# A change to a kernel

A Trainium2 kernel in raw Bass. Each change is traced through the code before it is run; then its result is given, and at the end why.

## The inputs

From the reference program:

~~~python
D_MODEL = 1024
BATCH = 1
SEQ = 256
DEPTH = 1
N_META = 16
GDN_HEADS = 8
GDN_DK = 128
GDN_DV = 128
CONV_WIDTH = 4
CHUNK = 64
ATT_HEADS = 8
ATT_KV_HEADS = 2
ATT_HD = 128
ATT_GROUP = ATT_HEADS // ATT_KV_HEADS
IDX_HEADS = 8
IDX_HD = 64
TOPK_MAX = 256
Q_BLOCK = 128
ROPE_THETA = 10000.0
D_FF = 4 * D_MODEL
EPS = 1e-6
GDN_QK_W = GDN_HEADS * GDN_DK
GDN_V_W = GDN_HEADS * GDN_DV
ATT_Q_W = ATT_HEADS * ATT_HD
ATT_KV_W = ATT_KV_HEADS * ATT_HD
SPLITS = (GDN_QK_W, GDN_QK_W, GDN_V_W, GDN_V_W, GDN_HEADS, GDN_HEADS,
          ATT_Q_W, ATT_KV_W, ATT_KV_W, IDX_HEADS * IDX_HD, IDX_HD, IDX_HEADS,
          D_MODEL, D_MODEL)
N_IN = sum(SPLITS)
DEPTH_2 = 2
HEAD_DIM = 64
MIX_HEADS = 12
MIX_WIDTH = MIX_HEADS * HEAD_DIM
MEM_HEADS = 4
MEM_WIDTH = MEM_HEADS * HEAD_DIM
MEM_LEN = 256
CONV_WIDTH_2 = 3
ROPE_DIM = HEAD_DIM // 4
ROPE_THETA_2 = 500000.0
MOBA_BLOCK = 256
MOBA_TOPK = 3
MOBA_Q_CHUNK = 16
D_FF_2 = 2816
N_EXPERTS = 8
TOP_K = 2
LN_EPS = 1e-5
def setup_inputs(seed=0):
    out = dict(first_inputs(seed))
    for name, value in second_inputs(seed + 1).items():
        if name != "x":
            out[name + "_2"] = value
    return out
def setup_inputs(seed=0):
    import zlib
    import numpy as np
    out = dict(_drawn_inputs(seed))
    spreads = {}
    factors = {'post_mlp_norm': 2.806}
    for name, (base, spread) in spreads.items():
        noise = np.random.default_rng([zlib.crc32(name.encode()), seed]).standard_normal(out[name].shape)
        drawn = base * np.exp(spread * noise) if base else spread * noise
        out[name] = jnp.asarray(drawn.astype(out[name].dtype))
    for name, factor in factors.items():
        out[name] = (out[name] * factor).astype(out[name].dtype)
    return out
~~~

## The kernel

This version passes the check below. Parts that the changes do not touch are left out, as marked.

~~~python
from contextlib import ExitStack
import numpy as np
import concourse.bass as bass
from concourse import mybir
F32 = mybir.dt.float32
F32R = mybir.dt.float32r
I32 = mybir.dt.int32
U32 = mybir.dt.uint32
ALU = mybir.AluOpType
ACT = mybir.ActivationFunctionType
AX = mybir.AxisListType.X
P = 128
NM = 16
SEQ = 256
# ... lines 15 to 84 left out
        self.now, self.passed, self.cast, self.last, self.tallied = None, {}, {}, None, None
    def stage(self, name):
        self.now = f"{self.name}_{name}"
    def did(self, *events):
        n = self.counts.total[self.now] = self.counts.total.get(self.now, 0) + 1
        self.last = (self.now, n)
        for ev in events:
            self.counts.value[ev] = (self.now, n)
        return self.sem(self.now), 1
# ... lines 94 to 100 left out
    def wait_ge(self, *events):
        for ev in events:
            name, n = self.counts.value.get(ev, (None, 0)) if isinstance(self.e, Idle) else self.counts.value[ev]
            if n > self.passed.get(name, 0):
                self.passed[name] = n
                self.e.wait_ge(self.sem(name), n)
# ... lines 107 to 113 left out
        self.turn, self.held, self.at, self.kept = 0, {}, {}, []
    def take(self, q, *key, keep=False):
        b = self.turn
        while b in self.kept:
            b = (b + 1) % len(self.banks)
        if keep:
            self.kept.append(b)
        self.turn = (b + 1) % len(self.banks)
        if b in self.held:
            q.wait_ge(*self.read.get(self.held[b], {}))
        self.held[b] = key
        self.at[key] = b
        return self.banks[b]
# ... lines 127 to 130 left out
    def drop(self, key, *events):
        for ev in events:
            self.read.setdefault(key, {})[ev] = True
class Pair:
    def __init__(self, hi, lo):
        self.hi, self.lo = hi, lo
class Weights:
    def __init__(self, tag):
        self.tag, self.blocks, self.at, self.slot, self.before = tag, [], {}, [], []
    def add(self, name, parts, shape):
        self.at[name] = len(self.blocks)
        self.blocks.append((parts, shape))
# ... lines 143 to 149 left out
def program(nc, A, cst, out):
    off, ncst = layout()
    ctx = ExitStack()
    with ctx:
# ... lines 154 to 171 left out
        bank = [ctx.enter_context(nc.psum_tensor(f"bank{i}", [P, 512], F32)) for i in range(8)]
        counts = Counts()
        plays, banks = emit(A, cst, out, sem, counts, off, arena, arena_r, ring, ring_r, hi_ring, C, vec, sm, posi, ix, flag, bank)
# ... lines 175 to 197 left out
def emit(A, cst, out, sem, counts, off, arena, arena_r, ring, ring_r, hi_ring, C, vec, sm, posi, ix, flag, bank):
# ... lines 199 to 224 left out
    B = Banks([b[:, :] for b in bank])
# ... lines 226 to 228 left out
    def source(w, k0, nk, c0, gw):
        return w[k0 * P:(k0 + nk) * P, c0:c0 + gw].rearrange("(k p) n -> p k n", p=P)
    def whole(v):
        return v
    W, WO = Weights("w"), Weights("o")
    win = A["w_in"][0]
# ... lines 235 to 245 stand in the diff
            up, down = A["w_gu_moe_2"][0, x], A["w_down_moe_2"][0, x]
            for j, (c0, n, nk) in enumerate(UPS):
                for side in range(2):
                    for k0 in range(0, 8, nk):
# ... lines 250 to 255 left out
    W.add(("ik", 0), [(lambda v: v[:, :, 0:64], source(win, 0, 8, C_IN["ik"], 64)),
                      (lambda v: v[:, :, 64:128], source(win, 0, 8, C_IN["ik"], 64))], (8, P))
    weigh("ak", win, C_IN["ak"], 256)
    weigh("av", win, C_IN["av"], 256)
    for name in ("aq", "gate_a", "gate_b"):
# ... lines 261 to 286 stand in the diff
    W.place(first_expert, NRAW, [NRAW, NRAW + 1] + [(first_expert + j) % NRAW for j in range(NRAW)])
    WO.place(0, NRAW, list(range(NBIG)))
    def halves(i, of):
        k, n = of.blocks[i][1]
        a, b = of.slot[i] * BLK, (i % NHI) * BLK
        return Pair(shaped(hi_ring[:, b:b + k * n], (k, n)), shaped(ring_r[:, a:a + k * n], (k, n)))
    def sp_blocks(q, of):
        for i, (parts, (k, n)) in enumerate(of.blocks):
            a = of.slot[i] * BLK
            slot = shaped(ring[:, a:a + k * n], (k, n))
            if of.before[i] is not None:
                q.wait_ge(("used", of.tag, of.before[i]))
# ... lines 299 to 303 left out
    def act_high(q, upto, of=None):
        of = of or W
        for i in range(q.cast.get(of.tag, 0), min(upto, len(of.blocks) - 1) + 1):
            m = int(np.prod(of.blocks[i][1]))
            a, b = of.slot[i] * BLK, (i % NHI) * BLK
            q.wait_ge(("in", of.tag, i))
            if i >= NHI:
                q.wait_ge(("used", of.tag, i - NHI))
            q.e.copy(hi_ring[:, b:b + m], ring[:, a:a + m]).then_inc(*q.did(("hi", of.tag, i)))
            q.cast[of.tag] = i + 1
    POOL_LOW = [W.at["aq", r] for r in range(1, 4)]
    def dve_low(q, upto, of=None):
        of = of or W
        for i in range(q.cast.get(of.tag, 0), min(upto, len(of.blocks) - 1) + 1):
            m = int(np.prod(of.blocks[i][1]))
            a, b = of.slot[i] * BLK, (i % NHI) * BLK
            q.cast[of.tag] = i + 1
            if of is W and i in POOL_LOW:
                continue
            q.wait_ge(("hi", of.tag, i))
            q.e.tensor_tensor(ring_r[:, a:a + m], ring[:, a:a + m], hi_ring[:, b:b + m].bitcast(F32), ALU.subtract).then_inc(*q.did(("lo", of.tag, i)))
# ... lines 325 to 328 left out
        q.e.tensor_tensor(ring_r[:, a:a + m], ring[:, a:a + m], hi_ring[:, b:b + m].bitcast(F32), ALU.subtract).then_inc(*q.did(("lo", W.tag, i)))
    def mm3(q, ps, a, b, first, last):
        q.e.matmul(ps, a[0], b[0], start=first, stop=False)
        q.e.matmul(ps, a[0], b[1], start=False, stop=False)
        return q.e.matmul(ps, a[1], b[0], start=False, stop=last)
    def pe_tiles(q, name, g, tile, x, x0, n, ready, j0=None):
# ... lines 335 to 337 left out
        for m in range(many):
# ... lines 339 to 341 left out
            for k in range(8):
                q.wait_ge(*ready(k))
                t = mm3(q, ps[:, 0:n], (w.hi[:, k, m * P:(m + 1) * P], w.lo[:, k, m * P:(m + 1) * P]),
                        (x.hi[:, k, x0:x0 + n], x.lo[:, k, x0:x0 + n]), k == 0, k == 7)
            t.then_inc(*q.did(("ps", tile, j), *([("used", W.tag, i)] if m == many - 1 else [])))
            yield j
    def pe_linear(q, name, g, tile, x, x0, n, ready, after=None):
# ... lines 349 to 351 left out
    def pe_opening(q, parts, x, x0, n, ready):
# ... lines 353 to 358 left out
                tiles.append((B.take(q, tile, 2 * g + m), w, m, [("ps", tile, 2 * g + m)] + ([("used", W.tag, i)] if m else [])))
        for k in range(8):
            q.wait_ge(*ready(k))
            for ps, w, m, ends in tiles:
                t = mm3(q, ps[:, 0:n], (w.hi[:, k, m * P:(m + 1) * P], w.lo[:, k, m * P:(m + 1) * P]),
# ... lines 364 to 389 stand in the diff
        q.wait_ge(("lo", W.tag, i))
        ps = B.take(q, tile, 2 * g + c)
        for k in range(8):
            q.wait_ge(*ready(k))
            t = mm3(q, ps[:, 0:256], (x.hi[:, k, c * P:(c + 1) * P], x.lo[:, k, c * P:(c + 1) * P]), (w.hi[:, k, :], w.lo[:, k, :]), k == 0, k == 7)
        t.then_inc(*q.did(("ps", tile, 2 * g + c), *([("used", W.tag, i)] if c else [])))
    def act_root_ahead(q):
        q.e.activation(idle1, one1, ACT.Sqrt).then_inc(*q.did())
# ... lines 398 to 414 left out
    for key, n in VECTORS:
# ... lines 416 to 425 left out
    blocks, first_blocks = at(19456, 16, 16), at(19712, 16, 16)
# ... lines 427 to 448 left out
    mg, xin2 = pair_at(13056, 8, SEQ), at(17152, 2, 1024)
    mix, n2, mix_gain = at(6528, 2, 1024), at(8576, 2, 1024), at(19200, 1024)
    mix_junk, x2_junk, qx2 = at(10624, 256), at(10880, 512), [at(11648 + SEQ * j, SEQ) for j in range(4)]
    mix_sq, x2_sq, r_mix, r_x2 = at(12672, 2, 4), at(12680, 2, 2), at(12684, 2), at(12686, 2)
    u_, dn = pair_at(2048, 32, SEQ), at(18432, 2, 1024)
    ut = [at(20480 + SEQ * j, SEQ) for j in range(4)]
    dn_gain, dn_junk, dn_sq, r_dn = at(22016, 1024), at(21504, 256), at(23040, 2, 4), at(23048, 2)
    xr, xv = at(0, 2, 1024), at(2048, 2, 1024)
# ... lines 457 to 463 left out
    mix2 = pair_at(6656, 8, SEQ)
# ... lines 465 to 472 left out
    gg = pair_at(6656, 22, SEQ)
# ... lines 474 to 488 left out
    alpha = float(4 ** 0.25)
# ... lines 490 to 509 left out
        ps = B.take(q, "small", 0, keep=True)
# ... lines 511 to 545 left out
        q.e.scalar_tensor_tensor(out=squares[1], in0=xin[:, 1, :], scalar=1.0, in1=xin[:, 1, :], op0=ALU.mult, op1=ALU.mult, accum_out=ss[:, 1:2]).then_inc(*q.did(("sums", 1)))
# ... lines 547 to 557 left out
        q.e.tensor_tensor(wsmall.lo, wsm, wsmall.hi.bitcast(F32), ALU.subtract).then_inc(*q.did(("lo", "small")))
# ... lines 559 to 580 left out
        ps = B.take(q, "rep")
# ... lines 582 to 584 left out
        ps = B.take(q, "cum")
# ... lines 586 to 618 left out
            q.e.tensor_tensor(aT[0:n, 8 * c:8 * c + 8], ps[0:n, 8:16], dtb[0:n, :], ALU.add).then_inc(*q.did(("at", c)))
# ... lines 620 to 673 left out
        ps = B.take(q, "decay", g[0])
# ... lines 675 to 678 left out
        ps, gl = B("decay", g[0]), slice(g[0], g[-1] + 1)
# ... lines 680 to 686 left out
        ps = B("decay", g[0])
# ... lines 688 to 702 left out
        ps = B.take(q, "beta", g[0])
# ... lines 704 to 712 left out
        dst, w0, c0 = chan[name]
# ... lines 714 to 720 left out
        dst, _, c0 = chan[name]
# ... lines 722 to 724 left out
        dst, w0, c0 = chan[name]
# ... lines 726 to 770 left out
        ps = B.take(q, "kT", g[0])
# ... lines 772 to 774 left out
        ps = B.take(q, "kk", g[0])
# ... lines 776 to 785 left out
            q.e.scalar_tensor_tensor(out=AT[:, m, :], in0=B("kk", g[0])[:, x * P:(x + 1) * P], scalar=rk[:, m:m + 1], in1=AT[:, m, :], op0=ALU.mult, op1=ALU.mult).then_inc(*q.did(("AT", g[0])))
# ... lines 787 to 793 left out
        ps = B.take(q, "vT", g[0])
# ... lines 795 to 804 left out
        ps = B.take(q, "qk", g[0])
# ... lines 806 to 960 left out
        q.e.tensor_tensor(blocks, blocks, first_blocks, ALU.add).then_inc(*q.did(("blocks",)))
# ... lines 962 to 990 left out
        ps = B.take(q, "D0", g[0])
# ... lines 992 to 1003 left out
        ps = B.take(q, "my", b)
# ... lines 1005 to 1011 left out
        ps = B.take(q, "mDT", b)
# ... lines 1013 to 1037 left out
        ps = B.take(q, "vn16")
# ... lines 1039 to 1092 left out
        ps = B.take(q, "y", i)
# ... lines 1094 to 1099 left out
        ps = B.take(q, "DT", i)
# ... lines 1101 to 1268 left out
        ps = B.take(q, "osum")
# ... lines 1270 to 1299 left out
        two = slice(2 * r, 2 * r + 2)
# ... lines 1301 to 1303 left out
        ps = B.take(q, "rope", *tile)
        q.wait_ge(*events)
        q.e.matmul(ps[:, 0:n], rot, d, start=True, stop=True).then_inc(*q.did(("ps", "rope", *tile)))
    def pool_rope(q, tile, d, cosn):
        q.wait_ge(("ps", "rope", *tile))
# ... lines 1309 to 1311 left out
        q.wait_ge(("ps", "rope", *tile), *free)
# ... lines 1313 to 1326 left out
        for c, (k0, n) in enumerate(((0, NM), (NM, P), (NM + P, P))):
# ... lines 1328 to 1357 left out
    def act_raw(q, name, j, dst, scale=1.0):
# ... lines 1359 to 1377 left out
        for c, (k0, n) in enumerate(((0, NM), (NM, P), (NM + P, P))):
# ... lines 1379 to 1392 left out
        nk = NM + P * (qt + 1)
# ... lines 1394 to 1570 left out
        for name, dst in GATED:
# ... lines 1572 to 1575 left out
        for name, dst in GATED:
# ... lines 1577 to 1586 left out
        for name, dst in GATED:
# ... lines 1588 to 1591 left out
    def act_sigmoids(q):
        for name, dst in GATED:
            q.wait_ge((name, 7))
            q.e.activation(dst, dst, ACT.Sigmoid).then_inc(*q.did(("sig", name)))
# ... lines 1596 to 1633 left out
    def sp_x_again(q):
        q.wait_all("dsa")
        q.e.dma_start(xin2, A["x"][0].rearrange("(a p) d -> p a d", p=P)).then_inc(*q.landed("in_x2", ("in", "x2")))
        sp_gain(q, "wo", "post_mix_norm", mix_gain)
    def act_keep(q, name, j, dst):
        q.wait_ge(("ps", name, j))
        q.e.copy(dst[:, j, :], B(name, j)[:, 0:SEQ]).then_inc(*q.did((name, j)))
        B.drop((name, j), (name, j))
    def dve_keep(q, name, j, dst):
        q.wait_ge(("ps", name, j))
        q.e.tensor_copy(dst[:, j, :], B(name, j)[:, 0:SEQ]).then_inc(*q.did((name, j)))
        B.drop((name, j), (name, j))
    def sp_memory(q):
        q.wait_ge(("ps", "wa", 7))
        q.e.dma_start(memin, A["mem_2"][0].rearrange("(a p) d -> p a d", p=P)).then_inc(*q.landed("in_mem", ("in", "mem")))
# ... lines 1649 to 1666 left out
    def dve_memory(q, layer):
        for c in range(2):
# ... lines 1669 to 1697 stand in the diff
            for hf in range(2):
# ... lines 1699 to 1709 left out
    def dve_weighed(q, ln, bufs, ks, gain, offset=None):
        for k in list(ks) + [ks[-1] + 1]:
# ... lines 1712 to 1721 left out
            if k - 1 in ks:
# ... lines 1723 to 1739 stand in the diff
        q.wait_ge(("rowroot", name, c))
        q.e.reciprocal(root[:, c:c + 1], root[:, c:c + 1]).then_inc(*q.did(("rowinv", name, c)))
        q.wait_ge(("rowinv", name, c))
    def dve_rows_normed(q, name, c, src, sums, root, more, event):
        dve_row_sum(q, name, c, sums, root)
        dve_row_inverse(q, name, c, root)
        q.wait_ge(("rowg", name, 3, c))
        for hf in range(2):
            part = slice(512 * hf, 512 * hf + 512)
            q.e.scalar_tensor_tensor(out=xr[:, c, part], in0=src[:, c, part], scalar=root[:, c:c + 1], in1=more[:, c, part], op0=ALU.mult, op1=ALU.add).then_inc(*q.did((*event, c, hf)))
    def sp_gain(q, name, key, dst):
# ... lines 1751 to 1760 stand in the diff
        pe_memory(q, 0, "v")
        pe_norm(q, "x2", n2)
        pe_memory(q, 1, "k")
# ... lines 1764 to 1782 stand in the diff
                q.e.activation(x2_junk, xr[:, c, 512 * hf:512 * hf + 512], ACT.Square, accum_out=x2_sq[:, c, hf:hf + 1]).then_inc(*q.did(("x2sq", c, hf)))
# ... lines 1784 to 1788 left out
        act_high(q, W.at[("mv", 1), 0])
        act_weighed(q, "x2", qx2, range(8))
# ... lines 1791 to 1809 stand in the diff
        for c in range(2):
            dve_row_inverse(q, "x2", c, r_x2)
            for hf in range(2):
                part = slice(512 * hf, 512 * hf + 512)
                q.e.tensor_scalar(n2[:, c, part], xr[:, c, part], r_x2[:, c:c + 1], None, ALU.mult).then_inc(*q.did(("z", "x2", c, hf)))
# ... lines 1815 to 1820 left out
    def pool_mix(q):
# ... lines 1822 to 1824 left out
        q.mark("mix")
# ... lines 1826 to 1832 stand in the diff
        for r in range(16):
            act_high(q, W.at["mlp_up", r] + 2)
            if r == 0:
                q.wait_all("mix")
            for j in (2 * r, 2 * r + 1):
# ... lines 1838 to 1841 left out
                B.drop(("mlp_up", j), ("relu", j))
# ... lines 1843 to 1861 stand in the diff
    def dve_mlp(q):
        for r in range(16):
            dve_low(q, W.at["mlp_up", r] + 2)
            for j in (2 * r, 2 * r + 1):
                q.wait_ge(("relu", j))
                q.e.tensor_tensor(ut[j % 4], ut[j % 4], ut[j % 4], ALU.mult).then_inc(*q.did(("usq", j)))
# ... lines 1868 to 1887 stand in the diff
        q.mark("mlp")
    def pool_mlp(q):
        q.mark("mlp")
    def dve_angles(q):
# ... lines 1892 to 1899 left out
        for big in (4096.0, 1.0):
            rest, parts = two_pi * big, []
            for bits in (8, 8):
                sc = 2.0 ** (bits - 1 - np.floor(np.log2(rest)))
                part = float(np.floor(rest * sc) / sc)
# ... lines 1905 to 1913 left out
            for part in parts:
                q.wait_ge(("ang", n[0]))
                q.e.scalar_tensor_tensor(out=ang, in0=kf, scalar=-part, in1=ang, op0=ALU.mult, op1=ALU.add).then_inc(*step())
# ... lines 1917 to 1923 left out
    def act_norm_roots(q, ln):
        act_root_ahead(q)
        for c in range(2):
            q.wait_ge(("mv", ln, c), ("eps",))
# ... lines 1928 to 1936 stand in the diff
        q.wait_ge(("moments", ln, 3, c))
# ... lines 1938 to 1940 left out
        q.wait_ge(("inv", ln, c))
# ... lines 1942 to 1951 stand in the diff
        q.e.tensor_tensor(xr[:, c, :], xv[:, c, :], gains[:, 0, :], ALU.mult).then_inc(*q.did(("y0", ln, c)))
        yield
        q.wait_ge(("y0", ln, c))
        q.e.tensor_tensor(xr[:, c, :], xr[:, c, :], gains[:, 1, :], ALU.add).then_inc(*q.did(("y", ln, c)))
# ... lines 1956 to 1959 left out
    def sp_gains(q, ln, names, li, *free):
        q.wait_ge(*free)
        for y, key in enumerate(names):
            r = vrows[key] + 8 * li
            q.e.dma_start(gains[:, y, :], A["vectors"][r:r + 8, :].rearrange("a (o b) -> o (a b)", o=1).to_broadcast([P, 1024])).then_inc(*q.landed("in_gains", ("in", "gains", ln)))
# ... lines 1965 to 2015 left out
    def act_pairs(q, H):
        nm, N = H.name, len(H.items)
        for i in range(N + 6):
            if i < N:
# ... lines 2020 to 2024 left out
                for e in range(2):
                    part = slice(e * nj * P, (e + 1) * nj * P)
                    q.e.activation(pb[:, part], ps[:, part], ACT.Exp, bias=H.top[i % 4][:, e:e + 1]).then_inc(*q.did(("exp", nm, i)))
# ... lines 2028 to 2040 left out
    def dve_pairs(q, H):
        nm, N = H.name, len(H.items)
        for i in range(N + 6):
            if i < N:
# ... lines 2045 to 2047 left out
                if u["causal"]:
                    last = ps[:, :, (nj - 1) * P:nj * P]
                    q.e.tensor_tensor(last, last, bc(cc("CB", P, 2 * P), 2), ALU.add).then_inc(*q.did(("masked", nm, i)))
# ... lines 2051 to 2066 left out
            if 0 <= i - 5 < N and (i - 5) % 2:
                u, qt = H.get(i - 5)[0:2]
                n, k, part = (i - 5) // 2, u["k2"], slice(qt * P, (qt + 1) * P)
# ... lines 2070 to 2075 left out
    def finish(pairs):
        for _ in pairs:
            pass
    def paired(nm, k):
        return [("mix2", nm, k - k % 2, qt) for qt in range(2)]
# ... lines 2081 to 2083 left out
    mem0 = Pairs("mem0", memory_pairs(0), 17452)
    def x3(k):
        return [("x", "x3", k - k % 2)]
    def pe_layer0(q):
        pe_opening(q, [("uc", r, "uc") for r in range(2)], X, 0, SEQ, x3)
        pe_linear(q, "uc", 2, "uc", X, 0, SEQ, x3)
        for r in range(3):
            pe_linear(q, "uh", r, "uh", X, 0, SEQ, x3)
        pe_linear(q, ("qm", 0), 0, ("qm", 0), X, 0, SEQ, x3)
# ... lines 2093 to 2099 stand in the diff
        act_raw(q, name, j, dst[:, j, :], 0.125)
    def act_layer0(q):
# ... lines 2102 to 2111 left out
        pairs = act_pairs(q, mem0)
        for r in range(3):
            act_high(q, W.at["ub", r] + 2)
# ... lines 2115 to 2122 stand in the diff
    def dve_layer0(q):
        for r in range(3):
            dve_low(q, W.at["uc", r] + 2)
# ... lines 2126 to 2141 left out
        for r in range(3):
            dve_low(q, W.at["ub", r] + 2)
            for j in (2 * r, 2 * r + 1):
                q.wait_ge(("ps", "ub", j), ("ztap", j, 2))
                q.e.tensor_tensor(uc[:, j, :], B("ub", j)[:, 0:SEQ], uc[:, j, :], ALU.mult).then_inc(*q.did(("ub", j)))
                B.drop(("ub", j), ("ub", j))
                if j:
# ... lines 2149 to 2157 stand in the diff
        q.wait_all("mlp")
        q.e.memset(zp[:, :, 0:2], 0.0).then_inc(*q.did(("zp0",)))
        q.mark("layer0")
    def pe_dense(q):
        pe_opening(q, [("dg", 0, "dg"), ("du", 0, "du")], X, 0, SEQ, lambda k: [("x", "a0", k)])
# ... lines 2163 to 2169 stand in the diff
        for j in range(11):
            act_high(q, W.at["dg", j] + 2)
            if j == 0:
                q.wait_all("layer0")
            for f in (2 * j, 2 * j + 1):
                q.wait_ge(("ps", "dg", f))
                if f >= 4:
                    q.wait_ge(("gg", f - 4))
                q.e.activation(gtmp[f % 4], B("dg", f)[:, 0:SEQ], ACT.Silu).then_inc(*q.did(("dsilu", f)))
                B.drop(("dg", f), ("dsilu", f))
# ... lines 2180 to 2188 stand in the diff
    def dve_dense(q):
        rest = dve_both_weighed(q, "a0")
        for j in range(11):
            dve_low(q, W.at["dg", j] + 2)
            dve_low(q, W.at["du", j] + 2)
            for f in (2 * j, 2 * j + 1):
# ... lines 2195 to 2197 left out
                if f:
                    dve_split(q, gg.hi[:, f - 1, :], gg.lo[:, f - 1, :], gtmp[(f - 1) % 4], ("gghi", f - 1), ("gg", f - 1))
# ... lines 2200 to 2209 stand in the diff
        q.mark("dense")
    ROPE_K = [(("kx", j), kx[:, j, :]) for j in range(6)]
    ROPE_Q = [(("qx", j), qx[:, j, :]) for j in range(6)]
    moba = Pairs("moba", memory_pairs(1) + [
# ... lines 2214 to 2217 left out
    def pe_layer1(q):
# ... lines 2219 to 2230 left out
        pe_linear(q, ("qm", 1), 0, ("qm", 1), X, 0, SEQ, xb0)
        q.mark("tokens")
# ... lines 2233 to 2239 stand in the diff
        for r in range(3):
            act_high(q, W.at["kx", r] + 2)
# ... lines 2242 to 2251 left out
                act_scaled(q, "qx", j, qx)
        act_high(q, W.at[("qm", 1), 0] + 2)
# ... lines 2254 to 2261 stand in the diff
            q.e.activation(yT[:, k, :], turned_part("a1", k), ACT.Identity, bias=vcol("ln1_b_2", 8 + k), scale=vcol("ln1_g_2", 8 + k)).then_inc(*q.did(("yT", "a1", k)))
            B.drop(("turned", "a1", k - k % 2), ("yT", "a1", k))
# ... lines 2264 to 2271 left out
    def dve_layer1(q):
# ... lines 2273 to 2293 left out
        dve_low(q, W.at[("qm", 1), 0] + 2)
        next(rest)
# ... lines 2296 to 2304 stand in the diff
    def pool_layer1(q):
# ... lines 2306 to 2315 left out
    def pe_router(q):
        q.wait_ge(("in", "router"))
        two = [B.take(q, "logits", c) for c in range(2)]
# ... lines 2319 to 2331 left out
        ps = B.take(q, "count")
        q.e.matmul(ps[:, 0:8], ones, sel[:, 0, :], start=True, stop=False)
        q.e.matmul(ps[:, 0:8], ones, sel[:, 1, :], start=False, stop=True).then_inc(*q.did(("ps", "count")))
    def act_router(q):
# ... lines 2336 to 2340 left out
        for c in range(2):
            q.e.activation(acc[:, c, :], xr[:, c, :], ACT.Copy, scale=alpha).then_inc(*q.did(("acc", "w", c, 0, -1), ("acc", "w", c, 1, -1)))
# ... lines 2343 to 2448 left out
        ps = R.banks.take(q, R.tag, "turn", x, f)
# ... lines 2450 to 2459 left out
    def pe_up(q, R, x):
        y0 = P * (x % 2)
        for j, (c0, n, nk) in enumerate(UPS):
            for side in range(2):
                ps = R.banks.take(q, R.tag, "up", x, j, side)
                for k0 in range(0, 8, nk):
# ... lines 2466 to 2471 left out
                    ends = [("ps", R.tag, "up", x, j, side), ("upped", R.tag, x)] if k == 7 else []
# ... lines 2473 to 2476 left out
        for j, (c0, n, nk) in enumerate(UPS):
# ... lines 2478 to 2487 left out
        for j, (c0, n, nk) in enumerate(UPS):
# ... lines 2489 to 2497 left out
        ps = [R.banks.take(q, R.tag, "down", x, hf) for hf in range(2)]
# ... lines 2499 to 2519 left out
        for hf in range(2):
# ... lines 2521 to 2527 left out
        for hf in range(2):
# ... lines 2529 to 2613 left out
        for y, key in enumerate(("ln2_g_2", "ln2_b_2")):
# ... lines 2615 to 2623 left out
    def dve_last(q):
# ... lines 2625 to 2631 left out
        for c in range(2):
# ... lines 2633 to 2635 left out
            for hf in range(2):
                part = slice(512 * hf, 512 * hf + 512)
                q.e.scalar_tensor_tensor(out=fin[:, c, part], in0=fin[:, c, part], scalar=lss[:, c:c + 1], in1=last_gb[:, 1, part], op0=ALU.mult, op1=ALU.add).then_inc(*q.did(("fin", c, hf)))
    def sp_last(q):
        for c in range(2):
            for hf in range(2):
                part = slice(512 * hf, 512 * hf + 512)
# ... lines 2643 to 2774 left out
    def sp(e):
        q = Engine(e, "sp", counts, sem)
        sp_first(q)
        for i in sp_blocks(q, W):
# ... lines 2779 to 2786 left out
            elif i == W.at["mlp_up", 2] + NRAW:
                q.wait_ge(("end", "mix", "pe"))
                sp_gain(q, "mlp_dn", "post_mlp_norm", dn_gain)
            elif i == W.at["uc", 0] + NRAW:
# ... lines 2791 to 2797 stand in the diff
        sp_beside(q)
# ... lines 2799 to 2827 left out
~~~

## The check

Each version is built for the chip and then run in the instruction-level simulator with its race detector on. The run must end, and the outputs must be finite and agree with the reference within bounds. A version can fail by a data race, a semaphore race, a deadlock, NaN or inf, wrong values, a read of memory that it has not written, or a refusal by the build. The simulator fills memory that was never written with NaN and refuses most reads of bytes that still belong to an earlier tile. The race detector takes semaphore waits and drains, with what follows from them, as order. Queue order serves between TensorE's matmuls and transposes, except in the row-tile case below; on another engine it does not order a compute instruction's write after an earlier compute instruction's read, whatever the distance. It also counts as data races, when nothing orders them, two engines on one PSUM bank and 32-partition quadrant, reads included; two matmuls from different row tiles of one tiling mode into one bank and quadrant; and two Pool instructions in which different Q7 cores both read or both write the same 16 partitions, the cores being counted from each operand's start partition. A wait on an engine's compute instruction covers its earlier compute instructions. Most reads of SBUF or PSUM bytes last written under another tensor's name are refused, padding included.

## Change 1, to the kernel above

~~~diff
--- before.py
+++ after.py
@@ -235,11 +235,11 @@
     def weigh(name, w, c0, ncols):
         for g in range(ncols // 256):
             W.add((name, g), [(whole, source(w, 0, 8, c0 + 256 * g, 256))], (8, 256))
-    def weigh_deep(name, w, KT):
-        for g in range(4):
-            for kb in range(0, KT, 8):
-                nk = min(8, KT - kb)
-                W.add((name, g, kb), [(whole, source(w, kb, nk, 256 * g, 256))], (nk, 256))
+    def weigh_rows(name, w, KT):
+        for hf in range(2):
+            for k0 in range(0, KT, 4):
+                nk = min(4, KT - k0)
+                W.add((name, hf, k0), [(whole, source(w, k0, nk, 512 * hf, 512))], (nk, 512))
     UPS = [(512 * j, 512, 4) for j in range(5)] + [(2560, 256, 8)]
     def weigh_experts(of):
         for x in range(8):
@@ -261,26 +261,26 @@
         weigh(name, win, C_IN[name], 1024)
     weigh("wa", A["w_branch_gdn"][0], 0, 1024)
     weigh("wb", A["w_branch_dsa"][0], 0, 1024)
-    weigh("wo", A["w_out"][0], 0, 1024)
+    weigh_rows("wo", A["w_out"][0], 8)
     for layer in range(2):
         weigh(("mk", layer), A["w_mem_kv_2"][layer], 0, 256)
         weigh(("mv", layer), A["w_mem_kv_2"][layer], 256, 256)
     weigh("mlp_up", A["w_up"][0], 0, 4096)
-    weigh_deep("mlp_dn", A["w_down"][0], 32)
+    weigh_rows("mlp_dn", A["w_down"][0], 32)
     weigh("uc", A["w_in_a_2"][0], 768, 768)
     weigh("uh", A["w_in_a_2"][0], 1536, 768)
     weigh(("qm", 0), A["w_in_a_2"][0], 2304, 256)
     weigh("ub", A["w_in_a_2"][0], 0, 768)
-    weigh(("o", 0), A["w_o_2"][0], 0, 1024)
+    weigh_rows(("o", 0), A["w_o_2"][0], 8)
     for j in range(11):
         W.add(("dg", j), [(whole, source(A["w_gu_dense_2"][0], 0, 8, 256 * j, 256))], (8, 256))
         W.add(("du", j), [(whole, source(A["w_gu_dense_2"][0], 0, 8, 2816 + 256 * j, 256))], (8, 256))
-    weigh_deep("dd", A["w_down_dense_2"][0], 22)
+    weigh_rows("dd", A["w_down_dense_2"][0], 22)
     weigh("kx", A["w_kv_shared_2"], 0, 768)
     weigh("vx", A["w_kv_shared_2"], 768, 768)
     weigh("qx", A["w_q_b_2"][0], 0, 768)
     weigh(("qm", 1), A["w_q_b_2"][0], 768, 256)
-    weigh(("o", 1), A["w_o_2"][1], 0, 1024)
+    weigh_rows(("o", 1), A["w_o_2"][1], 8)
     first_expert = len(W.blocks)
     weigh_experts(W)
     weigh_experts(WO)
@@ -364,26 +364,6 @@
                         (x.hi[:, k, x0:x0 + n], x.lo[:, k, x0:x0 + n]), k == 0, k == 7)
                 if k == 7:
                     t.then_inc(*q.did(*ends))
-    def pe_deep(q, name, KT, tile, x, ready, after):
-        for g in range(4):
-            ps = [B.take(q, tile, 2 * g + m) for m in range(2)]
-            for kb in range(0, KT, 8):
-                i = W.at[name, g, kb]
-                w = halves(i, W)
-                nk = W.blocks[i][1][0]
-                q.wait_ge(("lo", W.tag, i))
-                for m in range(2):
-                    for k in range(nk):
-                        kk = kb + k
-                        q.wait_ge(*ready(kk))
-                        t = mm3(q, ps[m][:, 0:SEQ], (w.hi[:, k, m * P:(m + 1) * P], w.lo[:, k, m * P:(m + 1) * P]),
-                                (x.hi[:, kk, :], x.lo[:, kk, :]), kk == 0, kk == KT - 1)
-                    ends = [("used", W.tag, i)] if m else []
-                    if kb + nk == KT:
-                        t.then_inc(*q.did(("ps", tile, 2 * g + m), *ends))
-                        after(2 * g + m)
-                    elif m:
-                        t.then_inc(*q.did(*ends))
     def pe_tokens(q, name, g, tile, x, ready, c):
         i = W.at[name, g]
         w = halves(i, W)
@@ -1669,29 +1649,45 @@
             q.wait_ge(("ps", ("mv", layer), c))
             q.e.tensor_copy(vms[layer][:, c, :, 0:64], B(("mv", layer), c)[:, 0:256].rearrange("p (h d) -> p h d", d=64)).then_inc(*q.did(("mv", layer, c)))
             B.drop((("mv", layer), c), ("mv", layer, c))
-    def pe_rows(q, name, tile, x, ready):
-        for r in range(4):
-            for c in range(2):
-                pe_tokens(q, name, r, tile, x, ready, c)
-    def pe_deep_rows(q, name, KT, tile, x, ready):
-        for g in range(4):
-            ps = [B.take(q, tile, 2 * g + c) for c in range(2)]
-            for kb in range(0, KT, 8):
-                i = W.at[name, g, kb]
-                w = halves(i, W)
-                nk = W.blocks[i][1][0]
-                q.wait_ge(("lo", W.tag, i))
-                for c in range(2):
-                    for k in range(nk):
-                        kk = kb + k
-                        q.wait_ge(*ready(kk))
-                        t = mm3(q, ps[c][:, 0:256], (x.hi[:, kk, c * P:(c + 1) * P], x.lo[:, kk, c * P:(c + 1) * P]),
-                                (w.hi[:, k, :], w.lo[:, k, :]), kk == 0, kk == KT - 1)
-                    ends = [("used", W.tag, i)] if c else []
-                    if kb + nk == KT:
-                        t.then_inc(*q.did(("ps", tile, 2 * g + c), *ends))
-                    elif c:
-                        t.then_inc(*q.did(*ends))
+    def row_blocks(name, KT):
+        return [(hf, k0, min(4, KT - k0)) for hf in range(2) for k0 in range(0, KT, 4)]
+    def row_banks(hf, c):
+        return [(hf, c, p) for p in range(2)] if hf and c else [(hf, c)]
+    def row_key(tile, r, c):
+        hf = r // 2
+        return (tile, hf, c, r % 2) if hf and c else (tile, hf, c)
+    def row_part(tile, r, c):
+        a = 0 if r // 2 and c else 256 * (r % 2)
+        return B(*row_key(tile, r, c))[:, a:a + 256]
+    def pe_row_block(q, name, KT, tile, x, ready, hf, k0, key):
+        i = W.at[name, hf, k0]
+        w = halves(i, W)
+        nk = W.blocks[i][1][0]
+        c, last = key[1], key == row_banks(hf, 1)[-1]
+        part = slice(0, 512) if len(key) == 2 else slice(256 * key[2], 256 * key[2] + 256)
+        q.wait_ge(("lo", W.tag, i))
+        for k in range(k0, k0 + nk):
+            q.wait_ge(*ready(k))
+            t = mm3(q, B(tile, *key)[:, 0:part.stop - part.start], (x.hi[:, k, c * P:(c + 1) * P], x.lo[:, k, c * P:(c + 1) * P]),
+                    (w.hi[:, k - k0, part], w.lo[:, k - k0, part]), k == 0, k == KT - 1)
+        ends = [("used", W.tag, i)] if last else []
+        if k0 + nk == KT:
+            ends += [("ps", tile, 2 * hf + r, c) for r in ((0, 1) if len(key) == 2 else (key[2],))]
+        if ends:
+            t.then_inc(*q.did(*ends))
+    def pe_rows(q, name, KT, tile, x, ready):
+        starts = list(range(0, KT, 4))
+        for hf in range(2):
+            keys = row_banks(hf, 0) + row_banks(hf, 1)
+            for key in keys:
+                B.take(q, tile, *key)
+            for k0 in starts[:-2]:
+                for key in keys:
+                    pe_row_block(q, name, KT, tile, x, ready, hf, k0, key)
+            for key in keys:
+                for k0 in starts[-2:]:
+                    pe_row_block(q, name, KT, tile, x, ready, hf, k0, key)
+            yield hf
     def pe_norm(q, ln, src):
         two = [B.take(q, "turned", ln, k) for k in range(0, 8, 2)]
         for c in range(2):
@@ -1723,17 +1719,17 @@
                 q.wait_ge(("q", ln, k - 1))
                 dve_split(q, X.hi[:, k - 1, :], X.lo[:, k - 1, :], bufs[(k - 1) % 4], ("xhi", ln, k - 1), ("x", ln, k - 1))
     def act_row_squares(q, name, r, c, junk, sums):
-        q.wait_ge(("ps", name, 2 * r + c))
-        q.e.activation(junk, B(name, 2 * r + c)[:, 0:256], ACT.Square, accum_out=sums[:, c, r:r + 1]).then_inc(*q.did(("rowsq", name, r, c)))
+        q.wait_ge(("ps", name, r, c))
+        q.e.activation(junk, row_part(name, r, c), ACT.Square, accum_out=sums[:, c, r:r + 1]).then_inc(*q.did(("rowsq", name, r, c)))
         q.wait_ge(("rowsq", name, r, c))
     def act_row_root(q, name, c, root):
         q.wait_ge(("rowsum", name, c), ("eps",))
         q.e.activation(root[:, c:c + 1], root[:, c:c + 1], ACT.Sqrt, bias=eps6, scale=1.0 / 1024).then_inc(*q.did(("rowroot", name, c)))
     def dve_row_gains(q, name, r, c, dst, gain):
         part = slice(256 * r, 256 * r + 256)
-        q.wait_ge(("rowsq", name, r, c), ("in", "gain", name))
-        q.e.tensor_tensor(dst[:, c, part], B(name, 2 * r + c)[:, 0:256], gain[:, part], ALU.mult).then_inc(*q.did(("rowg", name, r, c)))
-        B.drop((name, 2 * r + c), ("rowg", name, r, c))
+        q.wait_ge(*[("rowsq", name, y, c) for y in range(4) if row_key(name, y, c) == row_key(name, r, c)], ("in", "gain", name))
+        q.e.tensor_tensor(dst[:, c, part], row_part(name, r, c), gain[:, part], ALU.mult).then_inc(*q.did(("rowg", name, r, c)))
+        B.drop(row_key(name, r, c), ("rowg", name, r, c))
     def dve_row_sum(q, name, c, sums, root):
         q.e.tensor_reduce(root[:, c:c + 1], sums[:, c, :], AX, ALU.add).then_inc(*q.did(("rowsum", name, c)))
     def dve_row_inverse(q, name, c, root):
@@ -1751,10 +1747,8 @@
         r = vrows[key]
         q.e.dma_start(dst, A["vectors"][r:r + 8, :].rearrange("a (o b) -> o (a b)", o=1).to_broadcast([P, 1024])).then_inc(*q.landed("in_gain", ("in", "gain", name)))
     def pe_mix(q):
-        for r in range(4):
-            for c in range(2):
-                pe_tokens(q, "wo", r, "wo", mg, lambda k: [("mg", k)], c)
-            if r == 1:
+        for hf in pe_rows(q, "wo", 8, "wo", mg, lambda k: [("mg", k)]):
+            if hf == 0:
                 q.wait_ge(("in", "mem"))
                 pe_turned(q, "memT", memin)
         pe_memory(q, 0, "k")
@@ -1764,19 +1758,21 @@
         pe_memory(q, 1, "v")
         q.mark("mix")
     def act_mix(q):
-        for r in range(4):
-            act_high(q, W.at["wo", r] + 2)
-            if r == 0:
+        for hf, k0, nk in row_blocks("wo", 8):
+            act_high(q, W.at["wo", hf, k0] + 2)
+            if (hf, k0) == (0, 0):
                 q.wait_all("merge")
-            if r == 2:
+            if (hf, k0) == (1, 0):
                 for k in range(0, 8, 2):
                     act_split(q, flat(memT.hi[:, k:k + 2, :]), B("memT", k), ("ps", "memT", k), ("memThi", k))
-            if r == 3:
-                act_root_ahead(q)
-            for c in range(2):
-                act_row_squares(q, "wo", r, c, mix_junk, mix_sq)
-                if r == 3:
-                    act_row_root(q, "wo", c, r_mix)
+            if k0 == 4:
+                if hf:
+                    act_root_ahead(q)
+                for c in range(2):
+                    for r in (2 * hf, 2 * hf + 1):
+                        act_row_squares(q, "wo", r, c, mix_junk, mix_sq)
+                    if hf:
+                        act_row_root(q, "wo", c, r_mix)
         for c in range(2):
             for hf in range(2):
                 q.wait_ge(("x2", c, hf))
@@ -1791,19 +1787,21 @@
         act_memory(q, 1)
         q.mark("mix")
     def dve_mix(q):
-        for r in range(4):
-            dve_low(q, W.at["wo", r] + 2)
-            if r == 0:
+        for hf, k0, nk in row_blocks("wo", 8):
+            dve_low(q, W.at["wo", hf, k0] + 2)
+            if (hf, k0) == (0, 0):
                 q.wait_all("merge")
-            if r == 2:
+            if (hf, k0) == (1, 0):
                 for k in range(0, 8, 2):
                     dve_split(q, flat(memT.hi[:, k:k + 2, :]), flat(memT.lo[:, k:k + 2, :]), B("memT", k), ("memThi", k), ("memT", k))
                     B.drop(("memT", k), ("memT", k))
-            for c in range(2):
-                dve_row_gains(q, "wo", r, c, mix, mix_gain)
-                if r == 3:
-                    q.wait_ge(("in", "x2"))
-                    dve_rows_normed(q, "wo", c, mix, mix_sq, r_mix, xin2, ("x2",))
+            if k0 == 4:
+                for c in range(2):
+                    for r in (2 * hf, 2 * hf + 1):
+                        dve_row_gains(q, "wo", r, c, mix, mix_gain)
+                    if hf:
+                        q.wait_ge(("in", "x2"))
+                        dve_rows_normed(q, "wo", c, mix, mix_sq, r_mix, xin2, ("x2",))
         for c in range(2):
             q.wait_ge(("x2sq", c, 1))
             dve_row_sum(q, "x2", c, x2_sq, r_x2)
@@ -1826,7 +1824,7 @@
     def pe_mlp(q):
         for r in range(16):
             pe_linear(q, "mlp_up", r, "mlp_up", X, 0, SEQ, lambda k: [("x", "x2", k)])
-        pe_deep_rows(q, "mlp_dn", 32, "mlp_dn", u_, lambda k: [("u", k)])
+        finish(pe_rows(q, "mlp_dn", 32, "mlp_dn", u_, lambda k: [("u", k)]))
         pe_norm(q, "x3", xr)
         q.mark("mlp")
     def act_mlp(q):
@@ -1843,19 +1841,20 @@
                 if j:
                     act_split(q, u_.hi[:, j - 1, :], ut[(j - 1) % 4], ("usq", j - 1), ("uhi", j - 1))
         act_split(q, u_.hi[:, 31, :], ut[31 % 4], ("usq", 31), ("uhi", 31))
-        for g in range(4):
-            for kb in range(0, 32, 8):
-                act_high(q, W.at["mlp_dn", g, kb] + 2)
-            if g == 1:
+        for hf, k0, nk in row_blocks("mlp_dn", 32):
+            act_high(q, W.at["mlp_dn", hf, k0] + 2)
+            if (hf, k0) == (1, 0):
                 q.wait_ge(("angle",))
                 q.e.activation(sin2, ang, ACT.Sin).then_inc(*q.did(("sin2",)))
                 q.e.activation(kf, ang, ACT.Sin, scale=0.5).then_inc(*q.did(("sinhalf",)))
-            if g == 3:
-                act_root_ahead(q)
-            for c in range(2):
-                act_row_squares(q, "mlp_dn", g, c, dn_junk, dn_sq)
-                if g == 3:
-                    act_row_root(q, "mlp_dn", c, r_dn)
+            if k0 == 28:
+                if hf:
+                    act_root_ahead(q)
+                for c in range(2):
+                    for r in (2 * hf, 2 * hf + 1):
+                        act_row_squares(q, "mlp_dn", r, c, dn_junk, dn_sq)
+                    if hf:
+                        act_row_root(q, "mlp_dn", c, r_dn)
         for k in range(0, 8, 2):
             act_split(q, X.hi[:, k:k + 2, :], B("turned", "x3", k).rearrange("p (a t) -> p a t", a=2), ("ps", "turned", "x3", k), ("xhi", "x3", k))
         q.mark("mlp")
@@ -1868,20 +1867,21 @@
                 if j:
                     dve_split(q, u_.hi[:, j - 1, :], u_.lo[:, j - 1, :], ut[(j - 1) % 4], ("uhi", j - 1), ("u", j - 1))
         dve_split(q, u_.hi[:, 31, :], u_.lo[:, 31, :], ut[31 % 4], ("uhi", 31), ("u", 31))
-        for g in range(4):
-            for kb in range(0, 32, 8):
-                dve_low(q, W.at["mlp_dn", g, kb] + 2)
-            if g == 0:
+        for hf, k0, nk in row_blocks("mlp_dn", 32):
+            dve_low(q, W.at["mlp_dn", hf, k0] + 2)
+            if (hf, k0) == (0, 12):
                 dve_angles(q)
-            if g == 2:
+            if (hf, k0) == (1, 12):
                 q.wait_ge(("sinhalf",))
                 q.e.tensor_tensor(kf, kf, kf, ALU.mult).then_inc(*q.did(("halfsq",)))
                 q.wait_ge(("halfsq",))
                 q.e.tensor_scalar(cos2, kf, -2.0, 1.0, ALU.mult, ALU.add).then_inc(*q.did(("cos2",)))
-            for c in range(2):
-                dve_row_gains(q, "mlp_dn", g, c, dn, dn_gain)
-                if g == 3:
-                    dve_rows_normed(q, "mlp_dn", c, dn, dn_sq, r_dn, xr, ("z", "x3"))
+            if k0 == 28:
+                for c in range(2):
+                    for r in (2 * hf, 2 * hf + 1):
+                        dve_row_gains(q, "mlp_dn", r, c, dn, dn_gain)
+                    if hf:
+                        dve_rows_normed(q, "mlp_dn", c, dn, dn_sq, r_dn, xr, ("z", "x3"))
         for k in range(0, 8, 2):
             dve_split(q, X.hi[:, k:k + 2, :], X.lo[:, k:k + 2, :], B("turned", "x3", k).rearrange("p (a t) -> p a t", a=2), ("xhi", "x3", k), ("x", "x3", k))
             B.drop(("turned", "x3", k), ("x", "x3", k))
@@ -1928,9 +1928,9 @@
             q.e.activation(rr[:, c:c + 1], mv[:, c, 1:2], ACT.Sqrt, bias=eps5).then_inc(*q.did(("root", ln, c)))
     def dve_rows_added(q, tile, r, c, ln, *free):
         part = slice(256 * r, 256 * r + 256)
-        q.wait_ge(("ps", tile, 2 * r + c), *free)
-        q.e.scalar_tensor_tensor(out=xv[:, c, part], in0=xr[:, c, part], scalar=alpha, in1=B(tile, 2 * r + c)[:, 0:256], op0=ALU.mult, op1=ALU.add).then_inc(*q.did(("v", ln, r, c)))
-        B.drop((tile, 2 * r + c), ("v", ln, r, c))
+        q.wait_ge(("ps", tile, r, c), *free)
+        q.e.scalar_tensor_tensor(out=xv[:, c, part], in0=xr[:, c, part], scalar=alpha, in1=row_part(tile, r, c), op0=ALU.mult, op1=ALU.add).then_inc(*q.did(("v", ln, r, c)))
+        B.drop(row_key(tile, r, c), ("v", ln, r, c))
         q.wait_ge(("v", ln, r, c))
         q.e.bn_stats(parts6[:, c, 6 * r:6 * r + 6], xv[:, c, part]).then_inc(*q.did(("moments", ln, r, c)))
     def dve_rows_norm(q, ln, c):
@@ -1942,10 +1942,11 @@
         for hf in range(2):
             part = xv[:, c, 512 * hf:512 * hf + 512]
             q.e.tensor_scalar(part, part, mv[:, c, 0:1], rr[:, c:c + 1], ALU.subtract, ALU.mult).then_inc(*q.did(("z", ln, c, hf)))
-    def dve_rows_summed(q, tile, r, ln, free):
-        for c in range(2):
-            dve_rows_added(q, tile, r, c, ln, *free(c))
-            if r == 3:
+    def dve_rows_summed(q, tile, hf, ln, free):
+        for c in range(2):
+            for r in (2 * hf, 2 * hf + 1):
+                dve_rows_added(q, tile, r, c, ln, *free(c))
+            if hf:
                 dve_rows_norm(q, ln, c)
     def dve_rows_weighed(q, ln, c):
         q.wait_ge(("z", ln, c, 1), ("in", "gains", ln))
@@ -2093,7 +2094,7 @@
         pairs = pe_pairs(q, mem0)
         for r in range(3):
             pe_linear(q, "ub", r, "ub", X, 0, SEQ, x3, lambda j: advance(pairs, 2))
-        pe_rows(q, ("o", 0), "o0", mix2, lambda k: [("mix2", k)] if k < 6 else paired("mem0", k))
+        finish(pe_rows(q, ("o", 0), 8, "o0", mix2, lambda k: [("mix2", k)] if k < 6 else paired("mem0", k)))
         pe_norm(q, "a0", xv)
         q.mark("layer0")
     def act_scaled(q, name, j, dst):
@@ -2115,8 +2116,8 @@
             for j in (2 * r, 2 * r + 1):
                 act_split(q, mix2.hi[:, j, :], uc[:, j, :], ("ub", j), ("mix2hi", j))
                 advance(pairs, 2)
-        for r in range(4):
-            act_high(q, W.at[("o", 0), r] + 2)
+        for hf, k0, nk in row_blocks(("o", 0), 8):
+            act_high(q, W.at[("o", 0), hf, k0] + 2)
         act_norm_roots(q, "a0")
         act_weighed(q, "a0", qt, range(8))
         q.mark("layer0")
@@ -2149,9 +2150,10 @@
                     dve_split(q, mix2.hi[:, j - 1, :], mix2.lo[:, j - 1, :], uc[:, j - 1, :], ("mix2hi", j - 1), ("mix2", j - 1))
                 advance(pairs, 2)
         dve_split(q, mix2.hi[:, 5, :], mix2.lo[:, 5, :], uc[:, 5, :], ("mix2hi", 5), ("mix2", 5))
-        for r in range(4):
-            dve_low(q, W.at[("o", 0), r] + 2)
-            dve_rows_summed(q, "o0", r, "a0", lambda c: [("z", "x3", c, 1)])
+        for hf, k0, nk in row_blocks(("o", 0), 8):
+            dve_low(q, W.at[("o", 0), hf, k0] + 2)
+            if k0 == 4:
+                dve_rows_summed(q, "o0", hf, "a0", lambda c: [("z", "x3", c, 1)])
         dve_weighed(q, "a0", qt, range(8), vrows["ln1_g_2"], vrows["ln1_b_2"])
         q.mark("layer0")
     def pool_layer0(q):
@@ -2163,7 +2165,7 @@
         for j in range(1, 11):
             pe_linear(q, "dg", j, "dg", X, 0, SEQ, lambda k: [("x", "a0", k)])
             pe_linear(q, "du", j, "du", X, 0, SEQ, lambda k: [("x", "a0", k)])
-        pe_deep_rows(q, "dd", 22, "dd", gg, lambda k: [("gg", k)])
+        finish(pe_rows(q, "dd", 22, "dd", gg, lambda k: [("gg", k)]))
         pe_norm(q, "b0", xv)
         q.mark("dense")
     def act_dense(q):
@@ -2180,9 +2182,8 @@
             act_high(q, W.at["du", j] + 2)
             for f in (2 * j, 2 * j + 1):
                 act_split(q, gg.hi[:, f, :], gtmp[f % 4], ("gu", f), ("gghi", f))
-        for g in range(4):
-            for kb in range(0, 22, 8):
-                act_high(q, W.at["dd", g, kb] + 2)
+        for hf, k0, nk in row_blocks("dd", 22):
+            act_high(q, W.at["dd", hf, k0] + 2)
         act_norm_roots(q, "b0")
         act_weighed(q, "b0", qt, range(8))
         q.mark("dense")
@@ -2200,10 +2201,10 @@
             if j >= 2:
                 next(rest, None)
         dve_split(q, gg.hi[:, 21, :], gg.lo[:, 21, :], gtmp[21 % 4], ("gghi", 21), ("gg", 21))
-        for g in range(4):
-            for kb in range(0, 22, 8):
-                dve_low(q, W.at["dd", g, kb] + 2)
-            dve_rows_summed(q, "dd", g, "b0", lambda c: [("y", "a0", c)])
+        for hf, k0, nk in row_blocks("dd", 22):
+            dve_low(q, W.at["dd", hf, k0] + 2)
+            if k0 == 20:
+                dve_rows_summed(q, "dd", hf, "b0", lambda c: [("y", "a0", c)])
         dve_weighed(q, "b0", qt, range(8), vrows["ln2_g_2"], vrows["ln2_b_2"])
         q.mark("dense")
     def pool_dense(q):
@@ -2233,7 +2234,7 @@
         for tile, d in ROPE_Q[4:6]:
             pe_rope(q, tile, d, cc("R16"), ("raw", *tile))
         finish(pe_pairs(q, moba))
-        pe_rows(q, ("o", 1), "o1", mix2, lambda k: paired("moba", k))
+        finish(pe_rows(q, ("o", 1), 8, "o1", mix2, lambda k: paired("moba", k)))
         pe_norm(q, "a1", xv)
         q.mark("layer1")
     def act_layer1(q):
@@ -2254,8 +2255,8 @@
         for j in range(2):
             act_scaled(q, ("qm", 1), j, qm)
         finish(act_pairs(q, moba))
-        for r in range(4):
-            act_high(q, W.at[("o", 1), r] + 2)
+        for hf, k0, nk in row_blocks(("o", 1), 8):
+            act_high(q, W.at[("o", 1), hf, k0] + 2)
         act_norm_roots(q, "a1")
         for k in range(8):
             q.wait_ge(("ps", "turned", "a1", k - k % 2))
@@ -2296,9 +2297,10 @@
         next(rest, None)
         dve_rope_two(q, ROPE_Q, rope_q, 2)
         finish(dve_pairs(q, moba))
-        for r in range(4):
-            dve_low(q, W.at[("o", 1), r] + 2)
-            dve_rows_summed(q, "o1", r, "a1", lambda c: [("y", "b0", c)])
+        for hf, k0, nk in row_blocks(("o", 1), 8):
+            dve_low(q, W.at[("o", 1), hf, k0] + 2)
+            if k0 == 4:
+                dve_rows_summed(q, "o1", hf, "a1", lambda c: [("y", "b0", c)])
         for _ in dve_both_weighed(q, "a1"):
             pass
         q.mark("layer1")
@@ -2791,7 +2793,7 @@
                 sp_gains(q, "a0", ("ln1_g_2", "ln1_b_2"), 0, ("end", "mlp", "act"), ("end", "mlp", "dve"))
             elif i == W.at["dg", 6] + NRAW:
                 sp_gains(q, "b0", ("ln2_g_2", "ln2_b_2"), 0, ("y", "a0", 0), ("y", "a0", 1))
-            elif i == W.at[("o", 1), 3]:
+            elif i == W.at[("o", 1), 1, 4]:
                 sp_gains(q, "a1", ("ln1_g_2", "ln1_b_2"), 1, ("y", "b0", 0), ("y", "b0", 1))
             elif i == first_expert + NBIG:
                 look(q)
~~~

### Trace

1. The hunks in diff order.
 - `weigh_rows` replaces `weigh_deep`: W blocks of four k-tiles by 512 columns.
 - `wo`, `mlp_dn`, both `o` and `dd` use it.
 - `pe_deep` goes.
 - The old `pe_rows` and `pe_deep_rows` go. `row_blocks`, `row_banks`, `row_key`, `row_part`, `pe_row_block` and a generator `pe_rows` arrive, with bank keys (tile, hf, c) or (tile, 1, 1, p) and events ("ps", tile, r, c).
 - `act_row_squares` and `dve_row_gains` read `row_part`; the gains wait on more squares.
 - mix, mlp, layer0, dense and layer1 loop over `row_blocks` on ACT and DVE and run `pe_rows` on PE; the angle work moves.
 - `dve_rows_summed` goes by hf; `dve_rows_added` still goes by r and c and now reads `row_part`.
 - The `sp` index for the a1 gains is renamed.

2. Block counts. `wo` and each `o` had 4 blocks; now 2 halves × k0 in {0, 4} = 4. `mlp_dn` had 4×4 = 16; now 2×8 = 16. `dd` had 4×3 = 12; now 2×6 (k0 = 0..20, the last with nk = 2) = 12. All later indices stay, `first_expert` included. The size is 4×512 = 2048 elements, the same as 8×256, so ring slots fit. `W.at[("o", 1), 1, 4]` is the fourth block, as `W.at[("o", 1), 3]` was.

3. Operands. `source(w, k0, nk, 512 * hf, 512)` takes rows k0·128 to (k0+nk)·128, giving [128, nk, 512]. The matmul reads `w.hi[:, k - k0, part]` with up to 512 columns into a 512-wide F32 bank. The Trainium skill's PSUM page allows up to 512 fp32 columns per matmul, one bank, so the widest form is exactly full. For `dd`, k0 = 20 runs k = 20, 21, and k == KT-1 = 21 sets the stop.

4. Accumulation. Does interleaving several open groups lose partial sums? For hf = 0 the keys are (0,0) and (0,1): two banks. For hf = 1 they are (1,0), (1,1,0) and (1,1,1): three. Each group has a bank of its own and `start` only at k == 0. The skill says `first_mm` clears bits in its own bank, so no group touches another. Order within `mlp_dn`: k0 = 0..20 visit all keys in turn, then each key does 24 and 28. Every key meets k = 0..31 once in order.

5. Release of weights. `last = key == row_banks(hf, 1)[-1]` is (0,1) or (1,1,1), the final key in both loops. ("used", i) is therefore attached to the last matmul reading block i. For the final pair, block i-1 is released by the last key on its last read. Neither ACT rewriting `hi_ring` nor SP rewriting `ring` can overtake a reader.

6. Does holding the last two blocks together deadlock the rings? Take the pair i-1, i. PE needs lo(i) before used(i-1). ACT issues hi(i) at the loop turn for i-2, waiting used(i-NHI); with NHI as small as 2 that is used(i-2). For `mlp_dn` and `dd`, i-2 is a block of the same half finished before the pair. DVE issues lo(i) at that same turn. ACT then asks for hi(i+1), which waits at most used(i-1), and PE can supply that since lo(i) exists. For `wo`, the first pair's lo comes from the lookahead of earlier code; its second pair, blocks 2 and 3, is cast at turns (0,0) and (0,4), waiting at most used(0) and used(1), both from half 0. No cycle.

7. Banks in `pe_mix`. Half 0 takes two, memT four, half 1 three: nine of eight, so half 1 may take the bank of ("wo", 0, 0). `take` waits its reads, rowg r = 0 and 1, which `B.drop(row_key(name, r, c), ...)` files under the same key. DVE issues them at turn (0,4), before its memT work at (1,0). They need half 0 of PE, ACT's squares at (0,4) and SP's gain load, which waits for the dsa stage. Closed. In `mlp_dn`, 2 + 3 + 4 `turned` banks wrap likewise onto a half-0 bank, long since read.

8. Bank sharing between ACT and DVE. Rows r = 0 and 1 now lie in one bank, and the skill says two engines on one bank and quadrant collide, reads included. Can DVE's gain for r = 0 run while ACT squares r = 1? `dve_row_gains` waits ("rowsq", y) for every y with an equal `row_key`: for (0, c) that is y = 0, 1; for (1, 0) y = 2, 3; for (1, 1) only its own, as each r has a separate bank. PE fires both ps events at the end of a shared bank. At (1,1,0), PE goes on in another bank. No collision.

9. `row_part`: r = 3, c = 0 gives columns 256:512 of (tile,1,0); r = 3, c = 1 gives 0:256 of (tile,1,1,1). This agrees with `part` in `pe_row_block`.

10. ACT and DVE handshake at half 1, c = 0. ACT squares r = 2, 3, then waits ("rowsum", 0). DVE waits those two squares, gains both, and reduces `sums[:, 0, :]`; columns 0 and 1 were awaited at half 0. ACT's root follows, then `reciprocal`. For c = 1 it repeats, each r awaited singly. `mix_junk` is serialized by the wait after every square. `idle1` is touched once per stage, as `if hf` holds only at the last turn.

11. Angle moves. `dve_angles` ran after index 3 of `mlp_dn`; (0,12) is index 3, still before any `dn` write. ACT's Sin runs at index 8, after ("angle",). DVE's square runs at (1,12), index 11, after ("sinhalf",), as before. ACT reaches index 8 needing DVE only as far as index 3 and the lookahead; no loop of waits forms.

12. Row additions in layer0, dense and layer1. `dve_rows_added` waits ("ps", tile, r, c) and DVE alone reads those banks. bn_stats follows ("v", ...), and `dve_rows_norm` waits ("moments", ln, 3, c), whose engine wait covers r = 0..2. `if k0 == 20` is the last `dd` block of each half. ACT's roots come after every `act_high`, which needs SP's load and PE's release, and PE's row blocks do not wait for the roots.

13. SP's gate on a1 waits ("y", "b0", c), which DVE's `rest` gives before `finish(dve_pairs(q, moba))` and thus before `o1`. PE's pair (1,0),(1,4) can wait for that block without holding DVE. Old keys such as ("ps", "wo", j) in the lines left out cannot be checked; every printed user has been renamed. `finish` is a closure name bound before the plays run.

14. Weighing: the riskiest new access is DVE's gain read from a bank that ACT also reads, closed by the `row_key` comparison in `dve_row_gains`; next is the two-block hold, closed by the lookahead of two. No fault found, so the forecast is a clean run, with left-out references the remaining doubt.

Verdict before the run: it passes the check (chance of passing: 87 in 100).

### Result

The version passed the check. It also gave the right result on a Trainium2 chip.

## Why change 1 passed

A near version failed with a data race:

~~~text
PsumBankConflict: PSUM bank conflict (core 0): DVE READ(bank1) and the earlier Activation READ(bank1) both use PSUM bank 1, partitions 0-31, and nothing orders them: the earlier instruction is Activation instruction #312 and engine DVE is only synchronized with Activation instructions through #311.
Prior Instruction I-20483 : ACT Activation wait:S[act_mix]>=21 out=[dt.float32@arena_set+10624:[[23400, 128], [1, 256]], dt.float32@arena_set+12673:[[23400, 128], [1, 1]]] in=[dt.float32@bank1_set+256:[[512, 128], [1, 256]], 0, 1, 0] func=ActivationFunctionType.Square  update:S[act_mix]++1
[cut]
~~~

From that version to this one (the hunks that bear on the fault; one other is left out):

~~~diff
--- before.py
+++ after.py
@@ -1652,34 +1652,41 @@
     def row_blocks(name, KT):
         return [(hf, k0, min(4, KT - k0)) for hf in range(2) for k0 in range(0, KT, 4)]
-    def pe_row_block(q, name, KT, tile, x, ready, hf, k0, c, two):
+    def row_banks(hf, c):
+        return [(hf, c, p) for p in range(2)] if hf and c else [(hf, c)]
+    def row_key(tile, r, c):
+        hf = r // 2
+        return (tile, hf, c, r % 2) if hf and c else (tile, hf, c)
+    def row_part(tile, r, c):
+        a = 0 if r // 2 and c else 256 * (r % 2)
+        return B(*row_key(tile, r, c))[:, a:a + 256]
+    def pe_row_block(q, name, KT, tile, x, ready, hf, k0, key):
         i = W.at[name, hf, k0]
         w = halves(i, W)
         nk = W.blocks[i][1][0]
+        c, last = key[1], key == row_banks(hf, 1)[-1]
+        part = slice(0, 512) if len(key) == 2 else slice(256 * key[2], 256 * key[2] + 256)
         q.wait_ge(("lo", W.tag, i))
-        for p in range(two):
-            part = slice(512 // two * p, 512 // two * (p + 1))
-            for k in range(k0, k0 + nk):
-                q.wait_ge(*ready(k))
-                t = mm3(q, B(tile, hf, c)[:, part], (x.hi[:, k, c * P:(c + 1) * P], x.lo[:, k, c * P:(c + 1) * P]),
-                        (w.hi[:, k - k0, part], w.lo[:, k - k0, part]), k == 0, k == KT - 1)
-            ends = [("used", W.tag, i)] if c and p == two - 1 else []
-            if k0 + nk == KT:
-                ends += [("ps", tile, 2 * hf + p, c)] if two == 2 else [("ps", tile, 2 * hf + r, c) for r in range(2)]
-            if ends:
-                t.then_inc(*q.did(*ends))
+        for k in range(k0, k0 + nk):
+            q.wait_ge(*ready(k))
+            t = mm3(q, B(tile, *key)[:, 0:part.stop - part.start], (x.hi[:, k, c * P:(c + 1) * P], x.lo[:, k, c * P:(c + 1) * P]),
+                    (w.hi[:, k - k0, part], w.lo[:, k - k0, part]), k == 0, k == KT - 1)
+        ends = [("used", W.tag, i)] if last else []
+        if k0 + nk == KT:
+            ends += [("ps", tile, 2 * hf + r, c) for r in ((0, 1) if len(key) == 2 else (key[2],))]
+        if ends:
+            t.then_inc(*q.did(*ends))
     def pe_rows(q, name, KT, tile, x, ready):
+        starts = list(range(0, KT, 4))
         for hf in range(2):
-            for c in range(2):
-                B.take(q, tile, hf, c)
-            starts = list(range(0, KT, 4))
+            keys = row_banks(hf, 0) + row_banks(hf, 1)
+            for key in keys:
+                B.take(q, tile, *key)
             for k0 in starts[:-2]:
-                for c in range(2):
-                    pe_row_block(q, name, KT, tile, x, ready, hf, k0, c, 1)
-            for c in range(2):
+                for key in keys:
+                    pe_row_block(q, name, KT, tile, x, ready, hf, k0, key)
+            for key in keys:
                 for k0 in starts[-2:]:
-                    pe_row_block(q, name, KT, tile, x, ready, hf, k0, c, 2 if hf and c and k0 == starts[-1] else 1)
+                    pe_row_block(q, name, KT, tile, x, ready, hf, k0, key)
             yield hf
-    def row_part(tile, r, c):
-        return B(tile, r // 2, c)[:, 256 * (r % 2):256 * (r % 2) + 256]
     def pe_norm(q, ln, src):
         two = [B.take(q, "turned", ln, k) for k in range(0, 8, 2)]
@@ -1721,7 +1728,7 @@
     def dve_row_gains(q, name, r, c, dst, gain):
         part = slice(256 * r, 256 * r + 256)
-        q.wait_ge(("rowsq", name, r, c), ("in", "gain", name))
+        q.wait_ge(*[("rowsq", name, y, c) for y in range(4) if row_key(name, y, c) == row_key(name, r, c)], ("in", "gain", name))
         q.e.tensor_tensor(dst[:, c, part], row_part(name, r, c), gain[:, part], ALU.mult).then_inc(*q.did(("rowg", name, r, c)))
-        B.drop((name, r // 2, c), ("rowg", name, r, c))
+        B.drop(row_key(name, r, c), ("rowg", name, r, c))
     def dve_row_sum(q, name, c, sums, root):
         q.e.tensor_reduce(root[:, c:c + 1], sums[:, c, :], AX, ALU.add).then_inc(*q.did(("rowsum", name, c)))
~~~

The easiest break is ACT and DVE reading one PSUM bank together. Row parts r = 0 and 1 now lie side by side in the bank of key `(tile, hf, c)`. ACT squares each part and DVE multiplies it by the gain, so both read the bank. The Trainium skill's PSUM page counts two engines on one bank and quadrant as a collision, reads included.

`dve_row_gains` closes it by waiting for ("rowsq", name, y, c) for every y whose `row_key` equals that of r. In the near version it waited only for ("rowsq", name, r, c).

The message fits. ACT instruction #312 is a Square that reads bank1 from column 256 and accumulates into 12673. `mix_sq` starts at 12672, so this is `wo`, c = 0, r = 1. DVE was synchronized only through #311, so its read is likely the r = 0 gain.

For half 1, c = 1 the parts have separate banks, so each gain waits only for its own square. PE can also go on with (1, 1, 1) while (1, 1, 0) is read. The near version fired ("ps", tile, 2, 1) with part 3 still to be written in the same bank. The message shown does not report that conflict.

`B.drop(row_key(...))` keeps bank reuse tied to the same keys.

The trace in hindsight. No conclusion proved false here. Step 11 understated what ACT needs: its half-0 squares at index 7 wait for PE's block 7, whose lo DVE issues only at index 5, past index 3 and its lookahead; no loop forms, since DVE gets there without those squares. Step 8 decided it: it asked whether DVE's gain for r = 0 can run while ACT squares r = 1, which likely is the near version's pair, and closed it with the `row_key` wait. The recounts hold: 4, 16 and 12 blocks, indices 3, 8 and 11 for the angle work, and 2 + 4 + 3 = 9 takes. Step 6 rested on left-out lines for the value of NHI and for the lookahead before `wo`; step 7 for how `pe_turned` takes banks and whether a kept bank is released; step 13 for what `rest` yields. The simulator pass settles for this build that these hide no deadlock or race, and the chip run gave the right result.

To carry over. When a change packs two separately signalled result parts into one PSUM bank read by two engines, check that the second engine waits for the first engine's reads of every part in that bank, not only of its own part.
